# A change to a kernel

A Trainium2 kernel in Tile. Each change is traced through the code before it is run; then its result is given, and at the end why.

## The inputs

From the reference program:

~~~python
D_MODEL = 2048
BATCH = 1
SEQ = 512
DEPTH = 1
CTX_LEN = 256
GRID_W = 64
N_DIR = 2
D_MIX = D_MODEL
SSD_WIDTH = D_MIX // 2
GDN_WIDTH = D_MIX - SSD_WIDTH
SSD_HEAD_DIM = 64
SSD_HEADS = SSD_WIDTH // SSD_HEAD_DIM
SSD_GROUPS = 2
SSD_HEADS_PER_GROUP = SSD_HEADS // SSD_GROUPS
SSD_STATE = 128
SSD_CONV_DIM = SSD_WIDTH + 2 * SSD_GROUPS * SSD_STATE
GDN_HEAD_DIM = 128
GDN_HEADS = GDN_WIDTH // GDN_HEAD_DIM
GDN_CONV_DIM = 3 * GDN_WIDTH
CONV_K = 5
CHUNK = 128
EPS = 1e-6
OFF_XBC = D_MIX
OFF_DT = OFF_XBC + SSD_CONV_DIM
OFF_QKV = OFF_DT + N_DIR * SSD_HEADS
OFF_BETA = OFF_QKV + GDN_CONV_DIM
OFF_ALPHA = OFF_BETA + N_DIR * GDN_HEADS
IN_DIM = OFF_ALPHA + N_DIR * GDN_HEADS
DEPTH_2 = 2
PLE_DIM = 256
N_EVEN = (DEPTH_2 + 1) // 2
N_ODD = DEPTH_2 // 2
CHUNK_2 = 64
CONV_W = 4
A_DK = 128
A_WIDTH = D_MODEL // 2
A_HEADS = A_WIDTH // A_DK
A_DV = A_WIDTH // A_HEADS
A_QK = A_HEADS * A_DK
B_WIDTH = D_MODEL // 2
B_BLOCK = 128
B_BLOCKS = B_WIDTH // B_BLOCK
LRU_C = 8.0
def setup_inputs(seed=0):
    out = dict(first_inputs(seed))
    for name, value in second_inputs(seed + 1).items():
        if name != "x":
            out[name + "_2"] = value
    return out
def setup_inputs(seed=0):
    import zlib
    import numpy as np
    out = dict(_drawn_inputs(seed))
    spreads = {}
    factors = {'ctx': 3.457,
     'c_ctx': 4.806,
     'b_ada': 4.068,
     'post_norm_w': 3.183,
     'conv_ssd_b': 6.318,
     'ssd_d': 4.496,
     'ssd_norm_w': 3.596,
     'gdn_norm_w': 6.105,
     'e_norm_2': 4.794,
     'a_lb_logits_2': 8.0,
     'a_norm_2': 8.0,
     'b_conv_b_2': 3.45,
     'b_b_r_2': 8.0,
     'b_b_i_2': 5.551,
     'o_norm_2': 6.565,
     'c_conv_b_2': 200.0,
     'c_b_i_2': 64.0,
     'c_norm_2': 30.631,
     'ple_norm_2': 39.088,
     'final_norm_2': 20.534}
    for name, (base, spread) in spreads.items():
        noise = np.random.default_rng([zlib.crc32(name.encode()), seed]).standard_normal(out[name].shape)
        drawn = base * np.exp(spread * noise) if base else spread * noise
        out[name] = jnp.asarray(drawn.astype(out[name].dtype))
    for name, factor in factors.items():
        out[name] = (out[name] * factor).astype(out[name].dtype)
    return out
~~~

## The kernel

This version passes the check below. Parts that the changes do not touch are left out, as marked.

~~~python
import numpy as np
import concourse.bass as bass
import concourse.tile as tile
from concourse import mybir
from concourse.masks import make_identity
F32 = mybir.dt.float32
F32R = mybir.dt.float32r
AF = mybir.ActivationFunctionType
ALU = mybir.AluOpType
PSUM = bass.MemoryType.PSUM
# ... lines 11 to 16 stand in the diff
def _blocks(w, ncol=P):
    k, m = w.shape
    return np.ascontiguousarray(w.reshape(k // P, P, m // ncol, ncol).transpose(2, 1, 0, 3))
def layout(I):
    vec, off = [], {}
    pos = 0
    def put(name, v):
# ... lines 24 to 27 left out
        vec.append(a)
# ... lines 29 to 36 left out
    for j in range(5):
        put(f"cg{j}", I["conv_gdn_w"][0, j])
# ... lines 39 to 60 left out
    sc = np.zeros((96, 4), f32)
# ... lines 62 to 89 left out
    A["w_z"] = _blocks(wi[:, 0:2048])
    A["w_xbc"] = _blocks(wi[:, 2048:3584])
    A["w_qkv"] = _blocks(wi[:, 3616:6688])
# ... lines 93 to 107 left out
class Prog:
    def __init__(self, tc, D, off, out, tap=None):
        self.tc, self.nc, self.D, self.off, self.out = tc, tc.nc, D, off, out
        self.tap = tap or (lambda name, ap: None)
    def v(self, name, j=0, n=1):
        o, _ = self.off[name]
# ... lines 114 to 131 left out
    def gemm(self, blocks, kc=16):
        for _ in self.gemm_steps(blocks, kc):
            pass
    def gemm_steps(self, blocks, kc=16):
        nc, wp = self.nc, self.wp
        uses, total = {}, {}
        for b in blocks:
            for _, _, ap, key in b["acts"]:
                total[key] = total.get(key, 0) + 3 * kc
        qk = min(4, kc)
        for q in (self.order if kc == 16 else range(kc // qk)):
            sp = []
            for b in blocks:
                m = b["src"].shape[2]
                with self.tc.high_priority():
                    r = wp.tile([P, qk, m], F32, tag="wr", name="wr", bufs=self.wr_bufs)
                    nc.sync.dma_start(r, b["src"][:, q * qk:(q + 1) * qk, :])
                    hi = wp.tile([P, qk, m], F32R, tag="wh", name="wh", bufs=self.w_bufs)
                    lo = wp.tile([P, qk, m], F32R, tag="wl", name="wl", bufs=self.w_bufs)
                    nc.scalar.activation(out=hi, in_=r, func=AF.Copy)
                    nc.vector.tensor_tensor(out=lo, in0=r, in1=hi.bitcast(F32), op=SUB)
                sp.append((hi, lo))
            for kk in range(qk):
                k = q * qk + kk
                for b, (hi, lo) in zip(blocks, sp):
                    seq = []
                    for xh, xl, ap, key in b["acts"]:
                        seq.append((lo, xh[k], ap, key))
                    for xh, xl, ap, key in b["acts"]:
                        seq.append((hi, xl[k], ap, key))
                        seq.append((hi, xh[k], ap, key))
                    for w, x, ap, key in seq:
                        n = uses.get(key, 0)
                        uses[key] = n + 1
                        nc.tensor.matmul(ap, w[:, kk, :], x, start=(n == 0),
                                         stop=(n == total[key] - 1))
                        yield
        for b in sorted(blocks, key=lambda b: not b.get("first")):
            b["done"](*[a[2] for a in b["acts"]])
    def weave(self, steps, n, weight):
        self.steps, self.left, self.weight = steps, n, weight
    def feed(self, w):
        if self.steps is None:
            return
        n = int(self.left * w / max(self.weight, w) + 0.5)
        self.left -= n
        self.weight -= w
        for _ in range(n):
            next(self.steps, None)
    def feed_all(self):
        for _ in self.steps:
            pass
        self.steps = None
    def lat(self, src, hi, lo, done):
        m = src.shape[2]
        ps = self.pm.tile([P, 512], F32, tag="mm", name="mm")
        return dict(src=src, acts=[(hi, lo, ps[:m, :], id(ps))], done=done)
    def sc(self, name="sc"):
        return self.pq.tile([P, 512], F32, tag="sc", name=name)
    def split(self, raw, hi, lo, scale=None):
        nc = self.nc
        if scale is None:
            nc.scalar.activation(out=hi, in_=raw, func=AF.Copy)
            nc.vector.tensor_tensor(out=lo, in0=raw, in1=hi.bitcast(F32), op=SUB)
        else:
            nc.scalar.activation(out=hi, in_=raw, func=AF.Identity, scale=scale)
            nc.vector.scalar_tensor_tensor(out=lo, in0=raw, scalar=scale, in1=hi.bitcast(F32),
                                           op0=MUL, op1=SUB)
# ... lines 200 to 202 left out
        ps = self.sc("rs")
# ... lines 204 to 218 left out
    def startup(self):
        nc, D = self.nc, self.D
        self.xh, self.xl, self.ch, self.cl = [], [], [], []
        with self.tc.tile_pool(name="st", bufs=2, side="right") as st:
            acc = st.tile([P, 768], F32, name="acc", bufs=1)
            cc = st.tile([P, 16, 2], F32, name="cc", bufs=1)
            th = st.tile([P, 16, 2], F32, name="cth", bufs=1)
            for i, n in enumerate(("c", "cc")):
                nc.scalar.activation(out=th[:, :, i], in_=self.v(n, 0, 16), func=AF.Tanh, scale=0.5)
                nc.vector.scalar_tensor_tensor(out=cc[:, :, i], in0=th[:, :, i], scalar=1.0,
                                               in1=self.v(n, 0, 16), op0=ADD, op1=MUL)
            nc.vector.tensor_scalar(out=cc, in0=cc, scalar1=0.5, scalar2=None, op0=MUL)
            c4 = st.tile([P, 16, 4], F32R, name="c4", bufs=1)
            nc.scalar.activation(out=c4[:, :, 0:2], in_=cc, func=AF.Copy)
            nc.vector.tensor_tensor(out=c4[:, :, 2:4], in0=cc, in1=c4[:, :, 0:2].bitcast(F32), op=SUB)
            sel = st.tile([4, 2], F32, name="sel", bufs=1)
            nc.vector.tensor_tensor(out=sel, in0=self.ident[0:4, 0:2], in1=self.ident[0:4, 2:4], op=ADD)
            xr, cr, R, mod = [], [], acc, st.tile([P, 16, 2, 2], F32, name="mod", bufs=1)
            def modulation(k):
                pr = self.sc("pr")
                for q in range(8):
                    w = st.tile([P, 2, 256], F32, name="wa", bufs=10)
                    nc.sync.dma_start(w, D["wada"][k, :, 2 * q:2 * q + 2])
                    wh = st.tile([P, 2, 256], F32R, name="wah", bufs=6)
                    wl = st.tile([P, 2, 256], F32R, name="wal", bufs=6)
                    nc.scalar.activation(out=wh, in_=w, func=AF.Copy)
                    (nc.gpsimd if q % 4 == 3 else nc.vector).tensor_tensor(out=wl, in0=w, in1=wh.bitcast(F32), op=SUB)
                    for j in range(2):
                        for i, x in enumerate((wl, wh)):
                            nc.tensor.matmul(pr[0:4, 0:256], c4[:, 2 * q + j, :], x[:, j, :],
                                             start=(q + j + i == 0), stop=(q + j + i == 9))
                row = st.tile([4, 256], F32, name="row")
# ... lines 251 to 261 left out
            def square(k):
                for raw, pool, tag, n, src in ((xr, self.ap, "hi", 512, D["xT"]), (cr, self.cx, "chi", 256, D["ctxT"])):
                    raw.append(pool.tile([P, n], F32, tag=tag, name="raw"))
                    nc.sync.dma_start(raw[k], src[k])
                sq = acc if k == 0 else st.tile([P, 768], F32, name="sq")
# ... lines 267 to 271 left out
            def modulate(k):
                m = mod[:, k]
                for x, r, i, hs, ls, pool, tag in ((xr[k], R[:, 256:768], 0, self.xh, self.xl, self.ap, ""),
                                                   (cr[k], R[:, 0:256], 1, self.ch, self.cl, self.cx, "c")):
                    u = st.tile([P, 512], F32, name="u")[:, :x.shape[1]]
# ... lines 277 to 279 left out
                    hi = pool.tile([P, u.shape[1]], F32R, tag=tag + "hi", name="hi")
                    lo = pool.tile([P, u.shape[1]], F32R, tag=tag + "lo", name="xlo")
                    self.split(u, hi, lo)
                    hs.append(hi)
                    ls.append(lo)
# ... lines 285 to 289 left out
            for s in (slice(256, 768), slice(0, 256)):
                tmp = [st.tile([P, 768], F32, name="sq")[:, 0:512] for i in range(2)]
# ... lines 292 to 302 left out
    def h(self, name, j):
        o = self.off[name][0] - self.hc0 + j
        return self.hc[:, o:o + 1]
# ... lines 306 to 315 left out
    def conv5(self, ps, is_lat, taps, bias, out, th):
        nc = self.nc
        if is_lat:
            pad, n, r = self.padl[self.npl % len(self.padl)], 64, 8
            self.npl += 1
        else:
            pad, n, r = self.padc[self.npc % len(self.padc)], 256, 1
            self.npc += 1
        pv = ps.rearrange("p (r n) -> p r n", r=r)
        ov = out.rearrange("p (r n) -> p r n", r=r)
        nc.scalar.activation(out=pad[:, :, 2:n + 2], in_=pv, func=AF.Copy)
        if bias is None:
            nc.scalar.activation(out=out, in_=ps, func=AF.Identity, scale=taps[2])
        else:
            nc.scalar.activation(out=out, in_=ps, func=AF.Identity, scale=taps[2], bias=bias)
        for j in (0, 1, 3, 4):
            nc.vector.scalar_tensor_tensor(out=ov, in0=pad[:, :, j:j + n], scalar=taps[j], in1=ov,
                                           op0=MUL, op1=ADD)
        nc.scalar.activation(out=th, in_=out, func=AF.Tanh)
        nc.vector.scalar_tensor_tensor(out=out, in0=th, scalar=1.0, in1=out, op0=ADD, op1=MUL)
    def both(self, src, done, share=None):
        m = src.shape[2]
        ps = self.pm.tile([P, 512], F32, tag="mm", name="mm")
        if share is None:
# ... lines 340 to 342 left out
        return dict(src=src, keep=(ps, pc),
                    acts=[(self.xh, self.xl, ps[:m, :], "l%d" % id(ps)),
                          (self.ch, self.cl, pc[:m, o:o + 256], "c%d" % id(pc))], done=done)
    def conv_block(self, names, j, has_bias, sink):
        taps = [self.h(names + str(i), j) for i in range(5)]
        bias = self.h("cb", j) if has_bias else None
        def done(ps, pc=None):
            outs = []
            for p, n, t in ((pc, 256, "c"), (ps, 512, "l")):
                if p is None:
                    outs.append(None)
                    continue
                o = self.cv.tile([P, n], F32, tag="cv" + t, name="cv" + t)
                th = self.cv.tile([P, 512], F32, tag="cth", name="cth", bufs=1)
                self.conv5(p, t == "l", taps, bias, o, th[:, :n])
                outs.append(o)
            sink(outs[1], outs[0])
        return done
    def small_done(self, ps, pc):
        nc, b1 = self.nc, self.b1
        with self.tc.tile_pool(name="sm", bufs=1, side="right") as st:
            t = lambda n: st.tile([96, 768], F32, name=n)
# ... lines 365 to 367 left out
            scol = st.tile([96, 4], F32, name="scol")
            nc.sync.dma_start(scol, self.D["scol"])
            an = st.tile([96, 1], F32, name="an")
# ... lines 371 to 386 left out
            tot = st.tile([96, 6], F32, name="tot")
# ... lines 388 to 426 left out
    def ssd_pool_tiles(self):
        pass
    def ssd_bc(self, kind, lat, ctx):
        nc, sp = self.nc, self.sp
        if kind == "C":
            t = sp.tile([P, 512], F32, tag="Cf", name="Cf")
            nc.gpsimd.tensor_copy(t, lat)
# ... lines 434 to 436 left out
        nc.gpsimd.tensor_copy(t, lat)
        self.Bf = t
        self.Bt = sp.tile([P, 6, P], F32, tag="Bt", name="Bt")
        self.to_tm(self.Bt, lat, ctx)
    def to_tm(self, dst, lat, ctx, eng="act"):
        nc = self.nc
        for src, c0, n in ((ctx, 0, 2), (lat, 2, 4)):
# ... lines 444 to 458 left out
    def ssd_unit(self, u, xt):
# ... lines 460 to 466 left out
        for d in (1, 0):
            order = (1, 0, 5, 4, 3, 2) if d else (0, 1, 2, 3, 4, 5)
            r0 = 16 * d + h0
            H = None
            for i, c in enumerate(order):
# ... lines 472 to 480 left out
                if i < 5:
# ... lines 482 to 484 left out
                    ps = self.sc("st")
                    nc.tensor.matmul(ps[:, 0:256], self.Bt[:, c], xd, start=True, stop=True)
                    Hn = sp.tile([P, 256], F32, tag="H", name="H", bufs=3)
                    if H is None:
# ... lines 489 to 500 left out
    def ssd_diag(self, u, c, xt, y, yo, e, drow):
# ... lines 502 to 526 left out
        nc.vector.tensor_tensor(out=hv(t), in0=hv(yo[:, 0:256]), in1=e, op=MUL)
        xx = sp.tile([P, 256], F32, tag="xx", name="xx")
        nc.gpsimd.tensor_tensor(out=xx, in0=xt[:, c], in1=drow, op=MUL)
        nc.gpsimd.tensor_tensor(out=xx, in0=xx, in1=y[:, c - 2], op=ADD)
        nc.vector.tensor_tensor(out=t, in0=t, in1=xx, op=ADD)
# ... lines 532 to 538 stand in the diff
        vf = g.tile([P, 768], F32, name="vf")
        nc.sync.dma_start(vf, self.vD[h])
        E = g.tile([P, 768], F32, name="E")
        Rb = g.tile([P, 768], F32, name="Rgb")
        nc.sync.dma_start(E, self.AA[64 + h].partition_broadcast(P))
        nc.sync.dma_start(Rb, self.AA[72 + h].partition_broadcast(P))
        for c in range(6):
            s = slice(c * P, (c + 1) * P)
            nc.gpsimd.tensor_scalar(out=E[:, s], in0=E[:, s], scalar1=self.AAg[:, c, h:h + 1],
                                    scalar2=None, op0=SUB)
            nc.vector.scalar_tensor_tensor(out=E[:, s], in0=Rb[:, s], scalar=self.AAg[:, c, 8 + h:9 + h],
                                           in1=E[:, s], op0=SUB, op1=MIN)
        nc.scalar.activation(out=E, in_=E, func=AF.Exp)
        nc.sync.dma_start(self.ED[h], E[:, 256:768])
        kt = g.tile([P, 6, P], F32, name="kt")
        ss = g.tile([P, 6], F32, name="ss")
        junk = g.tile([P, P], F32, name="junk", bufs=1)
        for c0, n in ((0, 4), (4, 2)):
            q = self.sc("kT")
            self.transposes(q, None, [kf[:, (c0 + i) * P:(c0 + i + 1) * P] for i in range(n)])
            nc.scalar.activation(out=kt[:, c0:c0 + n], in_=v6(q[:, :n * P]), func=AF.Copy)
# ... lines 560 to 566 stand in the diff
        nc.gpsimd.tensor_tensor(out=ss, in0=ss, in1=self.half6, op=ALU.pow)
        for d in range(2):
            nc.vector.tensor_tensor(out=self.Dg[:, h, d], in0=self.beg[:, :, 8 * d + h], in1=rk2, op=MUL)
            nc.vector.tensor_tensor(out=self.DDE[:, h, d], in0=self.Dg[:, h, d],
                                    in1=self.DEg[:, :, 8 * d + h], op=MUL)
        vt = g.tile([P, 6, P], F32, name="vt")
        for c0, n in ((0, 4), (4, 2)):
            q = self.sc("vT")
# ... lines 575 to 581 stand in the diff
            for i in range(n):
                s = slice((c0 + i) * P, (c0 + i + 1) * P)
# ... lines 584 to 590 stand in the diff
            r = slice(32 * b, 32 * b + 32)
            nc.scalar.activation(out=Xc[r], in_=Xv[r, :, r], func=AF.Copy)
        xs = []
        for d in range(2):
            x = g.tile([P, 6, 32], F32, name=f"Xs{d}", bufs=1)
            nc.vector.tensor_tensor(out=x, in0=Xc, in1=self.Dg[:, h, d].unsqueeze(2).to_broadcast([P, 6, 32]),
                                    op=MUL)
            if d == 0:
# ... lines 599 to 605 stand in the diff
        flat = lambda t: t[h:h + 2].rearrange("a d c b r n -> (a d c b) (r n)")
        T = g.tile([n, 32, 32], F32, name="T", bufs=1)
        tf = T.rearrange("p r n -> p (r n)")
        nc.sync.dma_start(tf, flat(self.LX))
# ... lines 610 to 621 left out
    def phase_a(self):
        nc, tc, D = self.nc, self.tc, self.D
# ... lines 624 to 628 left out
        self.ktD, self.vtD = dt("ktD", [8, P, 6, P]), dt("vtD", [8, P, 6, P])
        self.XD = dt("XD", [8, P, 768])
        self.LX, self.LT = dt("LX", [8, 2, 6, 4, 32, 32]), dt("LT", [8, 2, 6, 4, 32, 32])
# ... lines 632 to 637 left out
        X, B, C = (lambda j: xbc[j]), (lambda g: xbc[8 + g]), (lambda g: xbc[10 + g])
        K, V = (lambda h: D["w_qkv"][8 + h]), (lambda h: D["w_qkv"][16 + h])
        self.xts = {}
        def sink_x(j):
            def f(lat, ctx):
# ... lines 643 to 646 left out
                self.to_tm(self.xts[u][:, :, o:o + P], lat, ctx)
            return f
        def sink_kv(dst, h):
            def f(lat, ctx):
                nc.sync.dma_start(dst[h, :, 256:768], lat)
# ... lines 652 to 654 left out
        bx = lambda j, **k: self.both(X(j), cb("cs", j, True, sink_x(j)), **k)
        bB = lambda g, **k: self.both(B(g), cb("cs", 8 + g, True, lambda l, c: self.ssd_bc("B", l, c)), **k)
        def bC(g):
            taps = cb("cs", 10 + g, True, lambda l, c: self.ssd_bc("C", l, c))
            return self.lat(C(g), self.xh, self.xl, lambda ps: taps(ps))
        bk = lambda h: self.both(K(h), cb("cg", 8 + h, False, sink_kv(self.kD, h)))
        bv = lambda h: self.both(V(h), cb("cg", 16 + h, False, sink_kv(self.vD, h)))
# ... lines 662 to 665 left out
        self.gemm([bB(0, share=(s0, 0)), bx(0, share=(s0, 256)), bx(1, share=(s1, 0)),
                   dict(self.both(D["w_small"], small, share=(s1, 256)), first=True)])
        self.pc.release()
        self.pq.release()
        self.pq = tc.alloc_tile_pool(name="pq", bufs=4, space=PSUM, reuse_waits="tile")
# ... lines 671 to 687 left out
        self.b2 = tc.alloc_tile_pool(name="b2", bufs=1, side="right")
        with tc.tile_pool(name="gp", bufs=1, side="right") as self.gp:
# ... lines 690 to 692 left out
            for h in range(2, 8):
                self.gemm([bk(h)])
                self.gemm([bv(h)])
                self.gdn_prep(h)
# ... lines 697 to 715 stand in the diff
        X = ld("X", [P, 6, P], self.XD[h].rearrange("p (c n) -> p c n", n=P))
        kf = ld("kf", [P, 768], self.kD[h], bufs=2)
        kt = ld("kt", [P, 6, P], self.ktD[h], bufs=2)
        vt = ld("vt", [P, 6, P], self.vtD[h], bufs=2)
# ... lines 720 to 726 left out
        D = [self.Dg[:, h, d] for d in range(2)]
        R, H = self.R32, self.R64
        W = [g.tile([P, 6, P], F32, name=f"W{d}", bufs=2) for d in range(2)]
# ... lines 730 to 736 left out
        for b in range(4):
            nc.gpsimd.tensor_tensor(out=self.X32[R[b], :, R[b ^ 1]], in0=X[R[b], :, R[b ^ 1]],
                                    in1=D[b & 1][R[b]].unsqueeze(2).to_broadcast([32, 6, 32]), op=MUL)
        for a in range(2):
            nc.gpsimd.tensor_tensor(out=self.X64[H[a], :, H[1 - a]], in0=X[H[a], :, H[1 - a]],
# ... lines 742 to 751 left out
        return dict(kf=kf, kt=kt, vt=vt, W=W, WF=WF, r1=r1, r2=r2)
    def gdn_merge(self, hd):
# ... lines 754 to 760 left out
            return v
        neg = lambda o, i: nc.vector.tensor_scalar(out=o, in0=i, scalar1=-1.0, scalar2=None, op0=MUL)
        q1 = prod(32, self.X32, r1)
        qc = g.tile([P, 6, 32], F32, name="qc")
# ... lines 765 to 771 stand in the diff
        t1 = self.t1
        neg(t1[R[1], :, 0:32], fb[R[1]])
# ... lines 774 to 791 stand in the diff
        return t
    def gdn_step(self, h, hd, cs, S, last=False):
        nc, g = self.nc, self.gq
        kf, kt, vt, W = hd["kf"], hd["kt"], hd["vt"], hd["W"]
        rs, vns, ves = [], [None, None], []
        for d, c in enumerate(cs):
            if S[d] is None:
                rs.append(vt[:, c])
                continue
            r = g.tile([P, P], F32, name="r", bufs=2)
            q = self.sc("ks")
            nc.tensor.matmul(q[:, 0:P], kf[:, c * P:(c + 1) * P], S[d], start=True, stop=True)
            nc.vector.scalar_tensor_tensor(out=r, in0=q[:, 0:P], scalar=self.EAg[:, c, 8 * d + h:8 * d + h + 1],
# ... lines 805 to 811 stand in the diff
            if not last:
                ve = g.tile([P, P], F32, name="ve", bufs=2)
                nc.vector.tensor_scalar(out=ve, in0=q[:, 0:P], scalar1=self.DDE[:, h, d, c:c + 1], scalar2=None, op0=MUL)
                ves.append(ve)
# ... lines 816 to 822 stand in the diff
        for d, c in enumerate(cs):
            q = self.sc("sn")
            nc.tensor.matmul(q[:, 0:P], kt[:, c], ves[d], start=True, stop=True)
            Sn[d] = g.tile([P, P], F32, name=f"S{d}", bufs=2)
            if S[d] is None:
                nc.scalar.activation(out=Sn[d], in_=q[:, 0:P], func=AF.Copy)
            else:
                nc.vector.scalar_tensor_tensor(out=Sn[d], in0=S[d], scalar=self.ETb[:, 32 + 8 * d + h, c:c + 1],
                                               in1=q[:, 0:P], op0=MUL, op1=ADD)
        return vns, Sn
    def gdn_ctx(self, h, hd):
# ... lines 834 to 840 stand in the diff
        E = self.load(g, "El", [P, 512], self.ED[h])
        qe = []
        for d in range(2):
            e = self.load(g, f"qe{d}", [P, 512], self.EA[64 + 8 * d + h].partition_broadcast(P))
            nc.vector.tensor_tensor(out=e, in0=e, in1=qf, op=MUL)
            qe.append(e)
        Y = []
        for y, m in ((g.tile([P, 512], F32, name="Yf"), self.mU), (E, self.mL)):
            nc.gpsimd.tensor_tensor(out=y.rearrange("p (c n) -> p c n", n=P), in0=E.rearrange("p (c n) -> p c n", n=P),
                                    in1=m.unsqueeze(1).to_broadcast([P, 4, P]), op=MUL)
            Y.append(y)
        q = self.sc("qk")
        for c in range(4):
            s = slice(c * P, (c + 1) * P)
            nc.tensor.matmul(q[:, s], kf[:, 256 + c * P:384 + c * P], qf[:, s], start=True, stop=True)
        for i, y in enumerate(Y):
# ... lines 857 to 859 left out
        nc.scalar.activation(out=sq, in_=qf, func=AF.Square)
        q = self.sc("qn")
        for c in range(4):
            nc.tensor.matmul(q[:, c:c + 1], sq[:, c * P:(c + 1) * P], self.ones[:, 0:1], start=True, stop=True)
        rq = g.tile([P, 4], F32, name="rq")
        nc.vector.tensor_scalar(out=rq, in0=q[:, 0:4], scalar1=EPS, scalar2=None, op0=ADD)
# ... lines 866 to 872 stand in the diff
            for d, c in enumerate(cs):
                q = self.sc("og")
                nc.tensor.matmul(q[:, 0:P], qe[d][:, (c - 2) * P:(c - 1) * P], S[d], start=True, stop=False)
                nc.tensor.matmul(q[:, 0:P], Y[d][:, c - 2], vn[d], start=False, stop=True)
                if i < 2:
                    nc.scalar.activation(out=o[:, c - 2], in_=q[:, 0:P], func=AF.Copy)
                else:
# ... lines 880 to 886 stand in the diff
            nc.scalar.activation(out=junk, in_=o[:, c], func=AF.Square, accum_out=ss[:, c:c + 1])
        t = g.tile([P, 4], F32, name="tq")
        nc.vector.tensor_scalar(out=rq, in0=rq, scalar1=float(P) ** -0.5, scalar2=None, op0=MUL)
        nc.vector.tensor_tensor(out=t, in0=rq, in1=rq, op=MUL)
# ... lines 891 to 897 left out
    def zgate(self, ps, pool, pin=lambda ins: ins):
        nc = self.nc
        zs = pool.tile([P, 512], F32, name="zs")
        pin(nc.scalar.activation(out=zs, in_=ps, func=AF.Tanh, scale=0.5))
        pin(nc.vector.scalar_tensor_tensor(out=zs, in0=zs, scalar=1.0, in1=ps, op0=ADD, op1=MUL))
        return zs
    def phase_b(self):
        nc, tc, D = self.nc, self.tc, self.D
        self.yF = self.dr.tile([16, P, 512], F32, name="yF")
        with (tc.tile_pool(name="cq", bufs=1) as self.cv, tc.tile_pool(name="gq", bufs=1, side="right", reuse_waits="tile") as g):
            self.gq = g
            self.pads_lat(self.cv)
            c6, big = [P, 6, P], [P, 512]
            for n, shape, bufs in (("kf", [P, 768], 2), ("kt", c6, 2), ("vt", c6, 2), ("t1", [P, 6, 64], 1),
                                   ("yg", big, 4), ("El", big, 1), ("qe0", big, 1), ("qe1", big, 1), ("Yf", big, 1),
                                   ("sqq", big, 2), ("X", c6, 1), ("W0", c6, 2), ("ZF", [P, 6, 32], 1),
                                   ("WB", [P, 6, 32], 1), ("ZB", [P, 6, 32], 1), ("WF", [P, 6, 32], 1)):
                g.tile(shape, F32, name=n, bufs=bufs, **(dict(tag="sqq") if n == "sqq" else {}))
# ... lines 916 to 924 left out
            for b in range(4):
                nc.gpsimd.memset(self.par[32 * b:32 * b + 32, 0:1], float(1 - b % 2))
                nc.gpsimd.memset(self.par[32 * b:32 * b + 32, 1:2], float(b % 2))
            gn = g.tile([P, 1], F32, name="gn")
# ... lines 929 to 967 stand in the diff
                        self.gdn_merge(nx)
# ... lines 969 to 976 stand in the diff
        nc.vector.scalar_tensor_tensor(out=yg, in0=yg, scalar=0.5, in1=z, op0=MUL, op1=MUL)
        self.ygs.append(yg)
        if h % 4 == 0:
            self.ssq = g.tile([P, 512], F32, name="acc")
            nc.scalar.activation(out=self.ssq, in_=yg, func=AF.Square)
        else:
# ... lines 983 to 996 stand in the diff
    def act(self, k, raw, scale=None):
        hi = self.ap.tile([P, raw.shape[1]], F32R, tag="hi", name="hi")
        lo = self.ap.tile([P, raw.shape[1]], F32R, tag="lo", name="xlo")
        self.split(raw, hi, lo, scale)
        self.xh[k], self.xl[k] = hi, lo
    def act_from(self, src, order):
        self.acts(order)
        for q in order:
            for k in range(4 * q, 4 * q + 4):
                self.act(k, self.load(self.rw, "araw", [P, 512], src[k], bufs=3))
    def stage(self, src, n, done, group=4, extra=(), filler=None):
        js = list(range(n))
        self.gemm([self.lat(src[j], self.xh, self.xl, (lambda ps, j=j: done(j, ps))) for j in js[:group]])
        m = 0
        for j in js[group:]:
            self.gemm([self.lat(src[j], self.xh, self.xl, (lambda ps, j=j: done(j, ps)))])
# ... lines 1013 to 1023 left out
    def sqtmp(self, pool):
        return [pool.tile([P, 512], F32, tag="sq", name="sq", bufs=2) for _ in range(2)]
    def merge(self):
        nc, tc, D = self.nc, self.tc, self.D
# ... lines 1028 to 1030 left out
        with tc.tile_pool(name="mp", bufs=1, side="right") as g:
# ... lines 1032 to 1046 left out
            def done(m, ps):
                mg[m] = g.tile([P, 512], F32, name="mg", bufs=16)
                nc.scalar.activation(out=mg[m], in_=ps, func=AF.Copy)
                self.squares(g, m, mg[m], acc)
            self.stage(D["w_out"], 16, done)
# ... lines 1052 to 1066 left out
    def ple_in(self, g, n):
        self.ph, self.pl = [], []
        for k in range(2 * n):
# ... lines 1070 to 1072 left out
            self.split(r, hi, lo)
            self.ph.append(hi)
            self.pl.append(lo)
    def ple(self, i, m, g):
        nc = self.nc
        acc = self.pacc[i]
        def done(ps):
            t = g.tile([P, 512], F32, name="plt", bufs=2)
            nc.scalar.activation(out=t, in_=ps, func=AF.Copy)
            nc.sync.dma_start(self.plD[i][m], t)
            self.squares(g, m, t, acc, nc.gpsimd, "psq")
        self.gemm([dict(src=self.D["plew"][i, m], done=done,
# ... lines 1085 to 1092 left out
    def scaled(self, pool, ps, rows, tag, bufs=2):
# ... lines 1094 to 1096 left out
    def silu_rows(self, pool, ps, tag, bufs=2, out=None):
        nc = self.nc
        zh = self.scaled(pool, ps, self.Rh, "zh")
        o = out if out is not None else pool.tile([P, 512], F32, tag=tag, name=tag, bufs=bufs)
# ... lines 1101 to 1116 left out
    def even(self):
        nc, tc, D = self.nc, self.tc, self.D
        self.yF = self.dr.tile([16, P, 512], F32, name="yF2")
        with tc.tile_pool(name="ep", bufs=1, side="right") as g:
# ... lines 1121 to 1180 left out
            one = lambda j, done: self.gemm([self.lat(D["e_in"][j], self.xh, self.xl, done)])
            self.hsD = self.dr.tile([8, P, 512], F32, name="hsD")
            pend = []
            def xb_done(n):
                def f(ps):
# ... lines 1186 to 1204 left out
                    pend.append((n, a, gx, u))
                    if n % 2:
                        for _, _, _, u in pend:
# ... lines 1208 to 1216 left out
            for h in range(8):
                box = {}
                def qd(ps):
                    box["q"] = self.silu_rows(g, ps, "qa", 2)
                def vd(ps):
                    box["v"] = self.scaled(g, ps, self.R, "va", 1)
                def zd(ps):
                    box["z"] = self.silu_rows(g, ps, "za", 2)
# ... lines 1225 to 1231 left out
                o = self.hgrn(h, box["q"], kT[h], bT[h], box["v"])
# ... lines 1233 to 1237 left out
                nc.vector.scalar_tensor_tensor(out=y, in0=q, scalar=self.v("a_norm", h), in1=box["z"], op0=MUL, op1=MUL)
# ... lines 1239 to 1249 left out
    def hgrn(self, h, q, k, b, v):
        nc, g = self.nc, self.g
        c4 = lambda t: t.rearrange("p (c n) -> p c n", n=P)
        vt = g.tile([P, 4, P], F32, name="vt_")
        t = self.sc("vT")
        self.transposes(t, None, [v[:, c * P:(c + 1) * P] for c in range(4)])
        nc.scalar.activation(out=vt, in_=c4(t), func=AF.Copy)
# ... lines 1257 to 1265 left out
        kt = g.tile([P, 4, P], F32, name="kt_")
        t = self.sc("kT")
        self.transposes(t, None, [ke[:, c * P:(c + 1) * P] for c in range(4)])
        nc.scalar.activation(out=kt, in_=c4(t), func=AF.Copy)
        at = g.tile([P, 4, P], F32, name="at")
# ... lines 1271 to 1297 left out
        for c in range(4):
            t = self.sc("oh")
            nc.tensor.matmul(t[:, 0:P], at[:, c], vt[:, c], start=True, stop=(S is None))
            if S is not None:
                nc.tensor.matmul(t[:, 0:P], qd[:, c * P:(c + 1) * P], S, start=False, stop=True)
            nc.scalar.activation(out=o[:, c], in_=t[:, 0:P], func=AF.Copy)
            if c < 3:
                t = self.sc("sh")
                nc.tensor.matmul(t[:, 0:P], kt[:, c], vt[:, c], start=True, stop=True)
                Sn = g.tile([P, P], F32, name="S", bufs=2)
                if S is None:
# ... lines 1309 to 1315 left out
    def tail(self, i, wname, res, nxt, order):
        nc, tc, D = self.nc, self.tc, self.D
        with tc.tile_pool(name=f"tp{i}", bufs=1, side="right") as g:
            self.act_from(self.yF, order)
# ... lines 1320 to 1322 left out
            def done(m, ps):
                hh[m] = self.load(g, "hh", [P, 512], res[m], bufs=16)
                nc.vector.tensor_tensor(out=hh[m], in0=ps, in1=hh[m], op=ADD)
            if i == 0:
                self.ple_in(g, 2)
            self.stage(D[wname], 16, done, extra=range(self.nple, 32) if i == 0 else (),
# ... lines 1329 to 1332 left out
            def gdone(m, ps, c=slice(0, 512)):
# ... lines 1334 to 1337 left out
                th = g.tile([P, 512], F32, name="th", bufs=2)[:, :n]
                nc.scalar.activation(out=th, in_=ps, func=AF.Tanh, scale=0.5)
                nc.vector.scalar_tensor_tensor(out=t, in0=th, scalar=1.0, in1=t, op0=ADD, op1=MUL)
# ... lines 1341 to 1354 left out
            for c in slice(0, 256), slice(256, 512):
                xh, xl = [x[:, c] for x in self.xh], [x[:, c] for x in self.xl]
                for m in range(full, 16):
                    ps = self.pm.tile([P, 512], F32, tag="mm", name="mm")
                    self.gemm([dict(src=D["pgate"][i, m], acts=[(xh, xl, ps[:, 0:256], id(ps))],
                                    done=lambda ps: gdone(m, ps, c))])
# ... lines 1361 to 1367 left out
    def odd(self):
        nc, tc, D = self.nc, self.tc, self.D
        self.yF = self.dr.tile([16, P, 512], F32, name="yF3")
        with tc.tile_pool(name="op", bufs=1, side="right") as g:
# ... lines 1372 to 1385 left out
            one = lambda j, done: self.gemm([self.lat(D["o_in"][j], self.xh, self.xl, done)])
            def qk_done(j, box):
                def f(ps):
                    o = g.tile([P, 512], F32, name="qk", bufs=4)
                    self.conv4(ps, [self.h(f"oc{i}", j) for i in range(4)], self.h("ocb", j), o)
                    th = g.tile([P, 512], F32, name="th", bufs=2)
                    nc.scalar.activation(out=th, in_=o, func=AF.Tanh)
                    nc.vector.scalar_tensor_tensor(out=o, in0=th, scalar=1.0, in1=o, op0=ADD, op1=MUL)
                    box.append(o)
                return f
            def v_done(vt, i):
                def f(ps):
# ... lines 1398 to 1400 left out
                    nc.scalar.activation(out=vt[:, :, i * P:(i + 1) * P],
                                         in_=q.rearrange("p (c n) -> p c n", n=P), func=AF.Copy)
                return f
            def gate(j):
                gt = []
                def og(ps):
                    t = self.scaled(g, ps, self.Rh, "zh")
                    a = g.tile([P, 512], F32, name="gt", bufs=4)
                    nc.scalar.activation(out=a, in_=t, func=AF.Tanh)
                    gt.append(a)
                def zz(ps):
                    t = self.silu_rows(g, ps, "zo", 2)
                    nc.vector.scalar_tensor_tensor(out=gt[0], in0=gt[0], scalar=1.0, in1=t, op0=ADD, op1=MUL)
                one(32 + j, og)
                one(48 + j, zz)
                return gt[0]
            def finish(h, o, gts):
                for i in range(2):
                    q = self.sc("oT")
                    self.transposes(q, None, [o[:, c, i * P:(i + 1) * P] for c in range(4)])
                    y = g.tile([P, 512], F32, name="y3", bufs=2)
                    nc.vector.scalar_tensor_tensor(out=y, in0=q, scalar=cnh[:, 2 * h + i:2 * h + i + 1], in1=gts[i],
                                                   op0=MUL, op1=MUL)
                    nc.sync.dma_start(self.yF[2 * h + i], y)
            for h in range(8):
                box = []
                vt = g.tile([P, 4, 257], F32, name="vt", bufs=2)
                nc.gpsimd.memset(vt[:, :, 256:257], 1.0)
                bl = [(h, qk_done(h, box)), (8 + h, qk_done(8 + h, box)),
                      (16 + 2 * h, v_done(vt, 0)), (17 + 2 * h, v_done(vt, 1))]
                if h == 0:
                    self.gemm([self.lat(D["o_small"], self.xh, self.xl, self.osmall)] +
                              [self.lat(D["o_in"][j], self.xh, self.xl, d) for j, d in bl[:3]])
# ... lines 1434 to 1436 left out
                o = self.mlstm(h, box[0], box[1], vt)
                gts = [gate(2 * h), gate(2 * h + 1)]
                finish(h, o, gts)
    def osmall(self, ps):
# ... lines 1441 to 1485 left out
        for i, x in enumerate((d, kw, m)):
# ... lines 1487 to 1491 left out
            self.tm.append(o)
    def mlstm(self, h, q, k, vt):
# ... lines 1494 to 1501 left out
        W = self.load(g, "Wm", [P, 512], self.cD[h].partition_broadcast(P), bufs=2)
# ... lines 1503 to 1507 left out
        t = self.sc("qk")
# ... lines 1509 to 1515 left out
        C = None
        for c in range(4):
            s = slice(c * P, (c + 1) * P)
            t = self.sc("nm")
            nc.tensor.matmul(t[:, 0:257], W[:, s], vt[:, c], start=True, stop=(C is None))
            if C is not None:
                nc.tensor.matmul(t[:, 0:257], qg[:, s], C, start=False, stop=True)
            nc.scalar.activation(out=o[:, c], in_=t[:, 0:257], func=AF.Copy)
            if c < 3:
                t = self.sc("cm")
                nc.tensor.matmul(t[:, 0:257], kw[:, c], vt[:, c], start=True, stop=True)
                Cn = g.tile([P, 257], F32, name="C", bufs=2)
                if C is None:
# ... lines 1529 to 1532 left out
                C = Cn
# ... lines 1534 to 1549 left out
    def run(self, stop=None):
        nc, tc = self.nc, self.tc
        self.wr_bufs, self.w_bufs = 4, 6
        self.order = (0, 1, 2, 3)
        with (tc.tile_pool(name="dr", bufs=1, space=DRAM) as self.dr,
              tc.tile_pool(name="cp", bufs=1) as self.cp,
              tc.tile_pool(name="wp", bufs=1) as self.wp,
              tc.tile_pool(name="ap", bufs=16) as self.ap,
              tc.tile_pool(name="pm", bufs=4, space=PSUM) as self.pm):
            self.pq = tc.alloc_tile_pool(name="pq0", bufs=2, space=PSUM)
            self.pc = tc.alloc_tile_pool(name="pc", bufs=2, space=PSUM)
            with tc.block(schedule_with_timeline_sim=True):
                self.consts()
                self.conv_consts()
                with tc.tile_pool(name="cx", bufs=16) as self.cx:
                    self.startup()
                    self.b1 = tc.alloc_tile_pool(name="b1", bufs=1, side="right")
                    with tc.tile_pool(name="cv", bufs=2) as self.cv:
                        self.pads(self.cv)
                        self.phase_a()
            if stop == "a":
                for n in ("yr", "kD", "vD", "ktD", "vtD", "XD", "ED", "LX", "LT"):
                    self.tap(n, getattr(self, n))
                self.b2.release()
# ... lines 1574 to 1576 left out
            self.rw = tc.alloc_tile_pool(name="rw", bufs=1)
            self.phase_b()
            self.b2.release()
# ... lines 1580 to 1605 left out
def kernel(**inputs):
    import concourse.bacc as bacc
    from concourse.bass_utils import run_bass_kernel_spmd
    I = {k: np.asarray(v) for k, v in inputs.items()}
    A, off = layout(I)
    nc = bacc.Bacc("TRN2", target_bir_lowering=False, num_devices=1)
    arrays, D = {}, {}
    for name, a in A.items():
        arrays["in_" + name] = a
        D[name] = nc.dram_tensor("in_" + name, a.shape, F32, kind="ExternalInput").ap()
    out = nc.dram_tensor("out", [16, P, 512], F32, kind="ExternalOutput").ap()
# ... lines 1617 to 1621 left out
~~~

## The check

Each version is built for the chip and then run in the instruction-level simulator with its race detector on. The run must end, and the outputs must be finite and agree with the reference within bounds. A version can fail by a data race, a semaphore race, a deadlock, NaN or inf, wrong values, a read of memory that it has not written, or a refusal by the build. The simulator fills memory that was never written with NaN and refuses most reads of bytes that still belong to an earlier tile. Tile gives a tile its slot at its first write; tiles of one tag take their slots in the order in which the code first writes them, while other ready work may be reordered; a deadlock over slots is found when the kernel is built.

## Change 1, to the kernel above

~~~diff
--- before.py
+++ after.py
@@ -11,6 +11,7 @@
 DRAM = bass.MemoryType.DRAM
 P = 128
 EPS = 1e-6
+FEED = dict(f0=20, q1=7, q2=8, q3=7, q4=8, ks=8, vn=8, sc=6, qk=9, so=4)
 MUL, ADD, SUB, MAX, MIN = ALU.mult, ALU.add, ALU.subtract, ALU.max, ALU.min
 def _fm(v):
     return np.ascontiguousarray(v).reshape(-1, P).T
@@ -532,7 +533,6 @@
         nc.vector.tensor_tensor(out=y[:, c - 2], in0=t, in1=yd[:, 0:256], op=ADD)
     def gdn_prep(self, h):
         nc, g = self.nc, self.gp
-        st = nc.scalar if h == 7 else nc.sync
         v6 = lambda a: a.rearrange("p (c n) -> p c n", n=P)
         kf = g.tile([P, 768], F32, name="kf")
         nc.sync.dma_start(kf, self.kD[h])
@@ -560,7 +560,7 @@
             for i in range(n):
                 nc.scalar.activation(out=junk, in_=q[:, i * P:(i + 1) * P], func=AF.Square,
                                      accum_out=ss[:, c0 + i:c0 + i + 1])
-        st.dma_start(self.ktD[h], kt)
+        nc.sync.dma_start(self.ktD[h], kt)
         nc.vector.tensor_scalar(out=ss, in0=ss, scalar1=EPS, scalar2=None, op0=ADD)
         rk2 = g.tile([P, 6], F32, name="rk2")
         nc.vector.reciprocal(out=rk2, in_=ss)
@@ -575,7 +575,7 @@
             self.transposes(q, None, [vf[:, (c0 + i) * P:(c0 + i + 1) * P] for i in range(n)])
             nc.vector.tensor_tensor(out=vt[:, c0:c0 + n], in0=v6(q[:, :n * P]),
                                     in1=ss[:, c0:c0 + n].unsqueeze(2).to_broadcast([P, n, P]), op=MUL)
-        st.dma_start(self.vtD[h], vt)
+        nc.sync.dma_start(self.vtD[h], vt)
         X = g.tile([P, 768], F32, name="X")
         for c0, n in ((0, 4), (4, 2)):
             q = self.sc("kk")
@@ -584,7 +584,7 @@
                 nc.tensor.matmul(q[:, i * P:(i + 1) * P], kf[:, s], kf[:, s], start=True, stop=True)
             nc.vector.tensor_tensor(out=X[:, c0 * P:(c0 + n) * P], in0=q[:, :n * P],
                                     in1=E[:, c0 * P:(c0 + n) * P], op=MUL)
-        st.dma_start(self.XD[h], X)
+        nc.sync.dma_start(self.XD[h], X)
         Xc = g.tile([P, 6, 32], F32, name="Xc", bufs=1)
         Xv = v6(X)
         for b in range(4):
@@ -599,7 +599,7 @@
                 xt = g.tile([P, 6, 32], F32, name="Xt", bufs=1)
                 nc.vector.transpose(out=xt.rearrange("p c n -> p (c n)"), in_=x.rearrange("p c n -> p (c n)"))
                 x = xt
-            st.dma_start(self.LX[h, d].rearrange("c b r n -> (b r) c n"), x)
+            nc.sync.dma_start(self.LX[h, d].rearrange("c b r n -> (b r) c n"), x)
     def gdn_solve(self, h, g, eng):
         nc = self.nc
         n = 96
@@ -697,19 +697,17 @@
                 if h == 3:
                     self.gdn_solve(2, self.gp, nc.gpsimd)
             self.qf = []
-            self.query(0)
-            self.query(1)
+            for h in range(2):
+                for _ in self.query(h):
+                    pass
             self.gemm([self.lat(D["w_z"][0], self.xh, self.xl, lambda ps: setattr(self, "z0", ps))])
     def query(self, h):
-        for _ in self.query_steps(h):
-            pass
-    def query_steps(self, h):
-        def done(ps):
-            o = self.b2.tile([P, 512], F32, name="qf", bufs=2)
-            th = self.cv.tile([P, 512], F32, tag="cth", name="cth", bufs=1)
-            self.conv5(ps, True, [self.h(f"cg{i}", h) for i in range(5)], None, o, th)
-            self.qf.append(o)
-        yield from self.gemm_steps([self.lat(self.D["w_qkv"][h], self.xh, self.xl, done)])
+        yield from self.gemm_steps([self.lat(self.D["w_qkv"][h], self.xh, self.xl, lambda ps: self.query_conv(h, ps))])
+    def query_conv(self, h, ps):
+        o = self.b2.tile([P, 512], F32, name="qf", bufs=2)
+        th = self.cv.tile([P, 512], F32, tag="cth", name="cth", bufs=1)
+        self.conv5(ps, True, [self.h(f"cg{i}", h) for i in range(5)], None, o, th)
+        self.qf.append(o)
     def gdn_load(self, h):
         nc, g = self.nc, self.gq
         ld = lambda n, s, src, **k: self.load(g, n, s, src, **k)
@@ -765,7 +763,7 @@
         nc.vector.tensor_copy(qc, q1)
         for b in range(4):
             nc.scalar.activation(out=self.X32[R[b], :, R[b ^ 1]], in_=q1[R[b]], func=AF.Copy)
-        self.feed(7)
+        self.feed(FEED["q1"])
         fb = prod(32, W[0], qc)
         nc.scalar.activation(out=W[0][R[2], :, R[2]], in_=WF[R[2]], func=AF.Copy)
         q2 = prod(32, self.X32, r2)
@@ -774,18 +772,18 @@
         neg(t1[R[2], :, 32:64], fb[R[2]])
         for b in range(4):
             neg(W[1 - (~b & 1)][R[b], :, R[b ^ 1]], q2[R[b]])
-        self.feed(8)
+        self.feed(FEED["q2"])
         q3 = prod(64, self.X64, t1)
         for a in range(2):
             nc.scalar.activation(out=self.X64[H[a], :, H[1 - a]], in_=q3[H[a]], func=AF.Copy)
         t2 = g.tile([P, 6, 64], F32, name="t2")
         nc.scalar.activation(out=t2[H[0]], in_=W[1][H[0], :, H[0]], func=AF.Copy)
         nc.scalar.activation(out=t2[H[1]], in_=W[0][H[1], :, H[1]], func=AF.Copy)
-        self.feed(7)
+        self.feed(FEED["q3"])
         q4 = prod(64, self.X64, t2)
         neg(W[0][H[0], :, H[1]], q4[H[0]])
         neg(W[1][H[1], :, H[0]], q4[H[1]])
-        self.feed(8)
+        self.feed(FEED["q4"])
     def load(self, pool, name, shape, src, bufs=1):
         t = pool.tile(shape, F32, name=name, bufs=bufs)
         self.nc.sync.dma_start(t, src)
@@ -805,7 +803,7 @@
                                            in1=vt[:, c], op0=MUL, op1=ADD)
             rs.append(r)
         if S[0] is not None:
-            self.feed(8)
+            self.feed(FEED["ks"])
         for d, c in enumerate(cs):
             q = self.sc("vn")
             nc.tensor.matmul(q[:, 0:P], W[d][:, c], rs[d], start=True, stop=True)
@@ -816,7 +814,7 @@
             if c >= 2:
                 vns[d] = g.tile([P, P], F32, name="vn", bufs=2)
                 nc.scalar.activation(out=vns[d], in_=q[:, 0:P], func=AF.Copy, scale=self.Dg[:, h, d, c:c + 1])
-        self.feed(6)
+        self.feed(FEED["vn"])
         if last:
             return vns, S
         Sn = [None, None]
@@ -834,7 +832,7 @@
         S = [None, None]
         for i in range(2):
             _, S = self.gdn_step(h, hd, (i, 1 - i), S)
-            self.feed(6)
+            self.feed(FEED["sc"])
         hd["S"] = S
     def gdn_lat(self, h, hd, qf):
         nc, g, kf = self.nc, self.gq, hd["kf"]
@@ -866,7 +864,7 @@
         nc.gpsimd.tensor_tensor(out=rq, in0=rq, in1=self.mhalf, op=ALU.pow)
         o = g.tile([P, 4, P], F32, name="o")
         S = hd["S"]
-        self.feed(6)
+        self.feed(FEED["qk"])
         for i in range(4):
             cs = 2 + i, 5 - i
             vn, Sn = self.gdn_step(h, hd, cs, S, last=(i == 3))
@@ -880,7 +878,7 @@
                     nc.vector.tensor_tensor(out=o[:, c - 2], in0=q[:, 0:P], in1=o[:, c - 2], op=ADD)
             S = Sn
             if i < 3:
-                self.feed(4)
+                self.feed(FEED["so"])
         ss = g.tile([P, 4], F32, name="sso")
         junk = g.tile([P, P], F32, name="junk")
         for c in range(4):
@@ -929,39 +927,56 @@
             nc.vector.tensor_scalar(out=gn, in0=self.v("gdnn"), scalar1=0.5, scalar2=None, op0=MUL)
             self.R32 = [slice(32 * b, 32 * b + 32) for b in range(4)]
             self.R64 = [slice(0, 64), slice(64, 128)]
-            self.ygs, o = [], [None] * 8
-            def zstep(m, box):
-                yield from self.gemm_steps([self.lat(D["w_z"][m], self.xh, self.xl,
-                                                     lambda ps: box.append(self.zgate(ps, self.b2)))])
-            def others(h):
-                box = []
-                if h < 6:
-                    yield from self.query_steps(h + 2)
-                if h:
-                    yield from zstep(h, box)
-                else:
-                    box.append(self.zgate(self.z0, self.b2, tc.keep_in_program_order))
-                self.ssd_gate(h, box[0])
-                for i, _ in enumerate(zstep(8 + h, box)):
-                    if i == 24 and h % 4 == 3:
-                        self.ssd_norm(h)
-                    yield
+            self.ygs, self.normed, o, z = [], 0, [None] * 8, [None] * 8
+            def finish(h):
                 q = self.sc("oT")
                 self.transposes(q, None, [o[h][:, c] for c in range(4)])
                 y = g.tile([P, 512], F32, name="yo", tag="sqq", bufs=2)
-                nc.vector.scalar_tensor_tensor(out=y, in0=q, scalar=gn, in1=box[1], op0=MUL, op1=MUL)
+                nc.vector.scalar_tensor_tensor(out=y, in0=q, scalar=gn, in1=z[h], op0=MUL, op1=MUL)
                 nc.sync.dma_start(self.yF[8 + h], y)
-            with tc.manual_schedule(engines={mybir.EngineType.PE}):
-                with tc.manual_schedule(engines={mybir.EngineType.SP}):
+            def gate(m, ps):
+                t = self.zgate(ps, self.b2)
+                if m >= 8:
+                    z[m - 8] = t
+                else:
+                    self.ssd_gate(m, t)
+            def others():
+                order = [("z", 8), ("q", 2)]
+                for h in range(1, 8):
+                    order += [("z", h), ("z", 8 + h)] + [("q", h + 2)] * (h < 6)
+                n = 0
+                for kind, m in order:
+                    if kind == "q":
+                        steps = self.query(m)
+                    else:
+                        steps = self.gemm_steps([self.lat(D["w_z"][m], self.xh, self.xl, lambda ps: gate(m, ps))])
+                    for i, _ in enumerate(steps):
+                        if i == 24:
+                            if len(self.ygs) == 4:
+                                self.ssd_norm()
+                        if i % 24 == 20:
+                            if n < 8 and o[n] is not None and z[n] is not None:
+                                finish(n)
+                                n += 1
+                        yield
+                if len(self.ygs) == 4:
+                    self.ssd_norm()
+                assert n == 7
+                finish(7)
+            E = mybir.EngineType
+            with tc.manual_schedule(engines={E.PE}):
+                wm = sum(FEED[n] for n in ("q1", "q2", "q3", "q4"))
+                wc = FEED["ks"] + 2 * FEED["vn"] + 2 * FEED["sc"]
+                wl = FEED["qk"] + 4 * (FEED["ks"] + FEED["vn"]) + 3 * FEED["so"]
+                self.weave(others(), 20 * 48, FEED["f0"] + 8 * (wm + wc + wl))
+                with tc.manual_schedule(engines={E.SP}):
                     with tc.high_priority():
                         hd = self.gdn_load(0)
-                    self.weave(others(0), 96, 198)
-                    self.feed(20)
+                    self.feed(FEED["f0"])
+                self.ssd_gate(0, self.zgate(self.z0, self.b2, tc.keep_in_program_order))
                 self.gdn_merge(hd)
                 self.gdn_ctx(0, hd)
                 for h in range(8):
-                    if h:
-                        self.weave(others(h), 144 if h < 6 else 96, 136 if h < 7 else 74)
                     nx = self.gdn_load(h + 1) if h < 7 else None
                     o[h] = self.gdn_lat(h, hd, self.qf[h])
                     if h < 7:
@@ -969,8 +984,8 @@
                         self.gdn_ctx(h + 1, nx)
                     if h in (0, 2):
                         self.gdn_solve(4 + h, g, nc.vector)
-                    self.feed_all()
                     hd = nx
+                self.feed_all()
     def ssd_gate(self, h, z):
         nc, g = self.nc, self.gq
         yg = self.load(g, "yg", [P, 512], self.yr[h], bufs=4)
@@ -983,14 +998,15 @@
             sq = g.tile([P, 512], F32, name="sqq", tag="sqq", bufs=2)
             nc.scalar.activation(out=sq, in_=yg, func=AF.Square)
             nc.gpsimd.tensor_tensor(out=self.ssq, in0=self.ssq, in1=sq, op=ADD)
-    def ssd_norm(self, h):
+    def ssd_norm(self):
         nc, g, acc = self.nc, self.gq, self.ssq
         self.rsqrt_rows(acc, 512, acc, [g.tile([P, 512], F32, name="sqq", tag="sqq", bufs=2) for _ in range(2)])
         for j, y in enumerate(self.ygs):
-            m = h - 3 + j
+            m = self.normed + j
             nc.vector.scalar_tensor_tensor(out=y, in0=y, scalar=self.v("ssdn", m), in1=acc, op0=MUL, op1=MUL)
             nc.sync.dma_start(self.yF[m], y)
         self.ygs = []
+        self.normed += 4
     def acts(self, order=(0, 1, 2, 3)):
         self.order = order
         self.xh, self.xl = [None] * 16, [None] * 16
~~~

### Trace

1. The hunks, in order.
- `FEED` is a new table of integer weights.
- In `gdn_prep`, `st` disappears, so head 7's stores of `ktD`, `vtD`, `XD` and `LX` go to `nc.sync`.
- `query` becomes a generator. `query_conv` holds the `qf` (bufs=2) and `cth` writes.
- The merge, step, ctx and lat feeds take `FEED` values. `vn` goes 6→8, `qk` 6→9, and the others are equal.
- `phase_b` gets one global generator `others()` over z and q units. `finish(h)` becomes conditional at `i % 24 == 20`. Tags touched include `zs`, `qf`, `sqq`, `yg`, `acc`, `o`, and PSUM `sc` and `mm`.
- `ssd_gate(0)` moves after the first feed, and `feed_all` moves after the head loop.
- `ssd_norm` takes its base from `self.normed`.

2. Stores moved to SP. Does a later load of `ktD` lose its order? Both are DRAM tiles, and Tile tracks their reads and writes and emits the semaphores whatever engine issues. Shapes and sources are unchanged. Closed.

3. Phase A queries. `for _ in self.query(h): pass` exhausts the generator, so the code after the last yield runs `done` and `qf` gains entries 0 and 1. The lambda's `h` is the generator's own parameter. Closed.

4. Unit list. z8, q2, then z1, z9, q3, and so on, then z6, z14, z7, z15: 2 + 5·3 + 2·2 = 21 units of 16·3 = 48 matmuls, or 1008 steps. `weave(..., 20 * 48, ...)` meters 960, and `feed_all` drains the remaining 48. Unit u runs its `done` at next number 48(u+1)+1. The `finish` test falls at 48u+21 and 48u+45. The lambda reads `m` while the loop still holds that unit. Closed.

5. Weights. wm = 30, wc = 8+16+12 = 36, wl = 9+64+12 = 85, total 20+8·151 = 1228. `feed` rounds `left*w/weight`: the first call is 960·20/1228 = 15.6 → 16. Merge 0 gives 5, 6, 5, 6 and ctx 0 gives 6, 5, 6, 6, 5, so lat 0 starts at step 66. It then adds 7, 6+6, 3, 6+6, 3, 6+6, 3, 6+6 and ends at 130.

6. `zs` has one slot, since `b2` has bufs=1. Is z8's gate still unread when z1's is written? `o[0]` is set at 130, the tests in u2 are at 117 and 141, and z1's `done` is at 145. `finish(0)` comes at 141, first. Carrying the rounding on, lat 1 ends at 245, lat 2 at 361 and lat 3 at 477. The finishes are at 261, 381 and 501, before z2 (289), z3 (433) and z4 (577). Later ones wait for z: z12 at 625 → `finish(4)` at 645; z13 at 769 → `finish(5)` at 789; z14 at 913 → `finish(6)` at 933. The next `zs` writers are z5 (721), z6 (865) and z7 (961). `zs` order holds.

7. `qf` has two slots. q2's `done` at 97 follows lat 0's reads, which precede its first feed. q7's is at 817, inside lat 6 and before lat 7, and after lat 5's reads. Each q arrives before its head. Closed.

8. `ssd_norm`. The fourth `yg` arrives at 433 and the norm at 432+25 = 457, before z4 makes a new `acc`. The second group is z7 at 961, norm in z15's unit. `normed` is 0, then 4. This matches the old m = h−3+j.

9. The attention output is `o = g.tile([P, 4, P], F32, name="o")` in pool `gq` with `bufs=1`, so one slot. Previously `feed_all` ran each head's finish before the next `gdn_lat`. Does each `finish(h)` still precede head h+1's first write of `o`?
- Middle trip: lat 5 first writes after its i=0 feeds, at about 666; `finish(4)` was at 645. Fine.
- Lat 6 starts at 768. Its feeds are 7 → 775, 7 → 782, 7 → 789. `finish(5)` falls on next 789, in the last feed before the `og` copy. It fits with nothing to spare.
- Lat 7: lat 6 ends at 837, merge 7 gives 6, 7, 6, 6 → 862, and ctx 7 gives 6, 5, 7, 6, 5 → 891. `qk` 7 → 898, i=0 feeds 7 and 6 → 911, and then the `og` copies write the new `o`. `finish(6)` is at 933, which is later.

10. Does that only delay ACT, or lock? The new `o` needs the slot of `o[6]`, whose release includes the transposes in `finish(6)`. Those run on PE, which is under `manual_schedule(engines={E.PE})`, so in program order. In lat 7, i=0 produces two `og` tiles whose readers write `o`, so both keep their `sc` slots. Next feed 3 → 914; i=1 feeds 7 and 7 → 928. Its `ks`, `vn` and `sn` tiles fit in the other two slots and are drained, and then its two `og` tiles fill them. `pq` has bufs=4, so all four are held. Feed 3 → 931. At i=2 `q = self.sc("ks")` and its matmul come before the feed that reaches 933. That matmul needs a fifth slot. PE cannot pass it to reach the transposes, which alone free `o`. That is a cycle: o slot → finish(6) → PE at ks → sc slot → og copy → o slot.

11. Lines 891 to 897, the end of `gdn_lat`, are left out. If a different tile were returned, the hold would not exist. The printed lines show `o` accumulated and squared there, and `finish` indexes it as `[:, c]`, the shape of `o`. The deciding return is not visible.

12. Other places. `yo` shares `sqq`, and the feeds lie after the uses of `sq` in the printed part of lat. Merge and step PSUM results are drained before their feeds. The final `assert n == 7` holds by counting. No new operand changes engine or memory kind.

13. Weighing. The `zs`, `qf`, `yg` and `acc` orders close by count. The one-slot `o` fails for head 7: its four PSUM readers wait on a finish that PE meets only after a matmul lacking a slot. That is independent of timing and should be found by the build. The forecast is a deadlock, with the unseen return as the reserve.

Verdict before the run: it deadlocks (chance of passing: 30 in 100).

### Result

The version deadlocked.

~~~text
DeadlockException: Deadlock detected!
Tile hi_12820 (needed by I-12822, InstActivation from kernel.py::195) is waiting for a slot of tag 'hi' (without tag= or offset=, a tile's tag is its name) of pool 'ap' (bufs=16); all of that tag's slots are held by hi_1089, hi_1192, hi_1295, hi_1398, hi_1501, hi_1604, hi_1707, hi_1810, hi_1913, hi_368, hi_471, hi_574, hi_677, hi_780, hi_883, hi_986.
Tile araw_12836 (needed by I-12837, InstDMACopy from kernel.py::789) is waiting for a slot of tag 'araw' (without tag= or offset=, a tile's tag is its name) of pool 'rw' (bufs=3); all of that tag's slots are held by araw_12818, araw_12824, araw_12830.
Tile o_12427 (needed by I-12485, InstActivation from kernel.py::876) is waiting for a slot of tag 'o' (without tag= or offset=, a tile's tag is its name) of pool 'gq' (bufs=1); all of that tag's slots are held by o_11932.
Tile wh_12772 (needed by I-12774, InstActivation from kernel.py::152) is waiting for a slot of tag 'wh' (without tag= or offset=, a tile's tag is its name) of pool 'wp' (bufs=6); all of that tag's slots are held by wh_12535, wh_12585, wh_12639, wh_12700, wh_12718, wh_12736.
Tile wr_13005 (needed by I-13006, InstDMACopy from kernel.py::149) is waiting for a slot of tag 'wr' (without tag= or offset=, a tile's tag is its name) of pool 'wp' (bufs=4); all of that tag's slots are held by wr_12770, wr_12987, wr_12993, wr_12999.
Tile ks_12563 (needed by I-12564, InstMatmult from kernel.py::801) is waiting for a slot of tag 'sc' of pool 'pq' (bufs=4); all of that tag's slots are held by og_12482, og_12486, og_12551, og_12555.
If the tiles on a line above must be live at the same time, raise bufs= for their tag or give some of them another tag.
  line 1633, in kernel: with tile.TileContext(nc) as tc:
~~~

## Trying a fix

Steps 9 and 10 found this. `o_12427` is head 7's output, waiting for `o_11932`, head 6's. `ks_12563` lacks a `sc` slot because og_12482, og_12486, og_12551 and og_12555 hold all four. The transposes of `finish(6)` must precede it on PE; z14 comes too late.

~~~diff
--- before.py
+++ after.py
@@ -944,5 +944,5 @@
                 order = [("z", 8), ("q", 2)]
                 for h in range(1, 8):
-                    order += [("z", h), ("z", 8 + h)] + [("q", h + 2)] * (h < 6)
+                    order += [("z", h), ("z", 8 + h)][::-1 if h == 6 else 1] + [("q", h + 2)] * (h < 6)
                 n = 0
                 for kind, m in order:
~~~

With z14 before z6, its gate comes at 865 and `finish(6)` at 885, after `o[6]` is set at 837 and before lat 7 starts at 891. The `zs` slot is free again before z6 writes it at 913; z7 and z15 keep their places, so the norm and `n == 7` hold. The count of steps and the space are unchanged. A second fault hidden behind the first remains the risk. Chance of passing: 85 in 100.

The patched version passed the check.

The run confirms that placing z14 before z6 removes the deadlock and that the check finds no second fault; it was in the simulator, not on a chip. The patch cures the fault by order. What it gives up is z6's place: its gate runs one unit later. Where the mark 885 falls against 837 and 891 rests on rounded feeds. The start of lat 7 at 891 is not its limit: the four `og` tiles fill `sc` only after the feed that ends at 928, and `finish(6)` must be emitted before that, and before z6 writes `zs` at 913. `bufs=2` for `o` would be another place, but whether the space allows it is not shown.

## Why change 1 failed

A one-slot tile is free for its next writer only after the last reader of the old one, and on an engine kept in program order that reader must not stand behind work that waits for the new writer. The order on PE comes from `tc.manual_schedule(engines={E.PE})`. In the original kernel, `self.feed_all()` at the end of every head put each finish before the next `gdn_lat`.

On a chip. The build stops while the instructions are being ordered, so no program exists and nothing reaches a chip.

The trace in hindsight. The forecast was right, and by the reported cause. Steps 9 and 10 decided it, and both hold. Recounting the rounded feeds gives the same marks.

Step 11 rested on left-out lines, the return of `gdn_lat`. The message settles that doubt, since the old `o` still holds the only slot. Step 12's remark on `sq` also leaned on partly unseen lines, and no run tests it alone. The patched version passed with the metering unchanged, so what the deadlock turned on was the place of z14's unit.

To carry over. When interleaved work is metered by weights instead of drained per iteration, recount for every iteration, the last ones included, whether the reader that frees a one-slot tile is emitted before the next writer's PSUM results fill their tag on an engine kept in program order. Where it comes too late, look at which unit supplies that reader's last input and whether that unit can go earlier without breaking the other one-slot tags.
